# A change to a kernel

A Trainium2 kernel in raw Bass. Each change is traced through the code before it is run; then its result is given, and at the end why.

## The inputs

From the reference program:

~~~python
D_MODEL = 1024
BATCH = 1
SEQ = 256
DEPTH = 1
GDN_HEADS = 4
GDN_DK = 128
GDN_DV = 128
ML_HEADS = 4
ML_DK = 128
ML_DV = 128
CONV_WIDTH = 4
CHUNK = 64
GATE_SOFTCAP = 15.0
N_EXPERTS = 32
TOP_K = 4
D_EXPERT = 1024
SWIGLU_LIMIT = 7.0
SWIGLU_ALPHA = 1.702
EXPERT_BLOCK = 256
NORM_EPS = 1e-6
GDN_QK = GDN_HEADS * GDN_DK
GDN_V = GDN_HEADS * GDN_DV
ML_QK = ML_HEADS * ML_DK
ML_V = ML_HEADS * ML_DV
IN_WIDTHS = (GDN_QK, GDN_QK, GDN_V, GDN_V, GDN_HEADS, GDN_HEADS,
             ML_QK, ML_QK, ML_V, ML_V, ML_HEADS, ML_HEADS,
             D_MODEL, D_MODEL)
D_IN = sum(IN_WIDTHS)
SPLIT_POINTS = [int(s) for s in np.cumsum(IN_WIDTHS)[:-1]]
kernel_name = "hybrid_gdn_mlstm_moe_block"
~~~

The reference program's inputs, by name, type and shape:

~~~text
x: float32 [1, 256, 1024]
norm_mix: float32 [1, 1024]
w_in: float32 [1, 1024, 6160]
gdn_conv: float32 [1, 4, 1536]
gdn_a_log: float32 [1, 4]
gdn_dt_bias: float32 [1, 4]
gdn_norm: float32 [1, 128]
ml_conv: float32 [1, 4, 1024]
ml_b_i: float32 [1, 4]
ml_b_f: float32 [1, 4]
ml_norm: float32 [1, 512]
w_up_gdn: float32 [1, 512, 1024]
w_up_ml: float32 [1, 512, 1024]
w_out: float32 [1, 1024, 1024]
norm_ffn: float32 [1, 1024]
w_router: float32 [1, 1024, 32]
b_router: float32 [1, 32]
w_gate_up: float32 [1, 32, 1024, 2048]
b_gate_up: float32 [1, 32, 2048]
w_down: float32 [1, 32, 1024, 1024]
b_down: float32 [1, 32, 1024]
norm_final: float32 [1024]
~~~

## The kernel

This version passes the check below. Parts that the changes do not touch are left out, as marked.

~~~python
from contextlib import ExitStack
import concourse.bass as bass
from concourse import mybir
F32 = mybir.dt.float32
I32 = mybir.dt.int32
U32 = mybir.dt.uint32
ALU = mybir.AluOpType
ACT = mybir.ActivationFunctionType
AX = mybir.AxisListType
P = 128
GATE_SOFTCAP = 15.0
SWIGLU_LIMIT = 7.0
SWIGLU_ALPHA = 1.702
TOP_K = 4
NORM_EPS = 1e-6
# ... lines 16 to 21 stand in the diff
                  ml_b_i, ml_b_f, ml_norm, w_up_gdn, w_up_ml, w_out, norm_ffn, w_router,
                  b_router, w_gate_up, b_gate_up, w_down, b_down, norm_final, out):
    _, S, D = x.shape
    E = w_router.shape[2]
    FE = w_down.shape[2]
    H = gdn_a_log.shape[1]
    DH = gdn_norm.shape[1]
    T = S // P
    KC = D // P
# ... lines 31 to 37 stand in the diff
    c_ga = 4 * width
    c_gb = c_ga + H
    c_mq = c_gb + H
    c_mk, c_mv, c_mo = c_mq + width, c_mq + 2 * width, c_mq + 3 * width
    c_mi = c_mq + 4 * width
    c_gg = c_mi + 2 * H
    c_gm = c_gg + D
    PW = PIECE // KC
    in_cols = [c + PW * i for c, n in ((c_gq, 2), (c_gk, 2), (c_mq, 2), (c_mk, 2), (c_gv, 2), (c_mv, 2),
                                       (c_gz, 2), (c_mo, 2), (c_gg, 4), (c_gm, 4)) for i in range(n)]
    N_IN = len(in_cols)
    CONV_PIECES, NAT_FIRST, GATE_FIRST = 10, 10, 16
    UP_FIRST = N_IN
# ... lines 51 to 57 stand in the diff
        sems = {}
        def sem(name):
# ... lines 60 to 66 stand in the diff
        cvg = sb("cvg", [P, 3 * HC, S])
# ... lines 68 to 84 stand in the diff
        ub = lt[:, 2:4, :, :].rearrange("p h t i -> p (h t) i")
        st = ltm[:, 0:2, :, :].rearrange("p h t i -> p (h t) i")
        om = hn[:, 0, :].rearrange("p (t c) -> p t c", t=T)
        og = hn[:, 1, :].rearrange("p (t c) -> p t c", t=T)
        scr = cvm[:, 2 * HC - 2:2 * HC, :].rearrange("p a s -> p (a s)")
        ident = sb("ident", [P, P])
        triu = sb("triu", [P, P])
        striu = sb("striu", [P, P])
        ones = sb("ones", [P, P])
# ... lines 94 to 97 left out
        wsc = sb("wsc", [P, KC, 4 * H])
# ... lines 99 to 101 left out
        mnorm = sb("mnorm", [P, width])
        fnorm = sb("fnorm", [P, D])
        brt = sb("brt", [P, E])
        wr = sb("wr", [P, KC, E])
# ... lines 106 to 116 left out
        rows = sb("rows", [2 * H, S])
        arow = sb("arow", [H, S])
        cmrow = sb("cmrow", [H, S])
# ... lines 120 to 123 left out
        lg = sb("lg", [P, T, E])
# ... lines 125 to 127 left out
        g4 = sb("g4", [P, T, TOP_K])
        gsum = sb("gsum", [P, T])
        eiota = sb("eiota", [P, E])
        siota = sb("siota", [P, SLOTS])
# ... lines 132 to 144 stand in the diff
        B = [b[:, :] for b in bank] + [bank45[:, 0, :], bank45[:, 1, :], bank67[:, 0, :], bank67[:, 1, :]]
        onehot = decay[:, 0, :, :]
        weighted = decay[:, 1, :, :]
# ... lines 148 to 153 left out
        glu_u = cvm[:, 2:4, :].rearrange("p a s -> p (a s)")
        glu_s = cvm[:, 4:6, :].rearrange("p a s -> p (a s)")
        ysb = vb[:, :, :, :].rearrange("p h t i -> p (h t i)")
# ... lines 157 to 166 stand in the diff
        up_v = [w.rearrange("l (k p) c -> p (l k) c", p=P) for w in (w_up_ml, w_up_gdn)]
# ... lines 168 to 216 stand in the diff
        @block.gpsimd
        def _(pool):
            n = [0]
            def link(ins):
                n[0] += 1
                ins.then_inc(sem("pool_step"), 1)
                pool.wait_ge(sem("pool_step"), n[0])
            link(pool.memset(ident[:, :], 0.0))
            pool.affine_select(out=ident[:, :], in_=ident[:, :], compare_op=ALU.not_equal, fill=1.0, base=0,
                               pattern=[[-1, P]], channel_multiplier=1).then_inc(sem("ident_ready"), 1)
            link(pool.memset(ones[:, :], 1.0))
            pool.affine_select(out=triu[:, :], in_=ones[:, :], compare_op=ALU.is_ge, fill=0.0, base=0,
                               pattern=[[1, P]], channel_multiplier=-1).then_inc(sem("masks_ready"), 1)
            pool.affine_select(out=striu[:, :], in_=ones[:, :], compare_op=ALU.is_ge, fill=0.0, base=-1,
                               pattern=[[1, P]], channel_multiplier=-1).then_inc(sem("masks_ready"), 1)
            link(pool.memset(level[:, :, :], 0.0))
            for m, s in enumerate(LEVELS):
                v = level[:, m, :].rearrange("p (b h r) -> p b h r", h=2, r=s)[:, :, 1, :]
                link(pool.memset(v, -1.0))
                link(pool.affine_select(out=v, in_=v, compare_op=ALU.is_ge, fill=0.0, base=0,
                                        pattern=[[-2 * s, P // (2 * s)], [0, s]], channel_multiplier=1))
                pool.affine_select(out=v, in_=v, compare_op=ALU.is_ge, fill=0.0, base=s - 1,
                                   pattern=[[2 * s, P // (2 * s)], [0, s]],
                                   channel_multiplier=-1).then_inc(sem("levels_ready"), 1)
            pool.iota(eiota[:, :], [[1, E]], base=0, channel_multiplier=0,
                      allow_small_or_imprecise_dtypes=True).then_inc(sem("tables_ready"), 1)
# ... lines 243 to 254 stand in the diff
                dst = B[6 + j % 2]
                landed(pe, j)
                if 2 <= j <= CONV_PIECES + 1:
# ... lines 258 to 264 stand in the diff
                            lhs, rhs = hT[:, k, c * P:(c + 1) * P], w[:, k, :]
                        else:
                            lhs, rhs = w[:, k, c * P:(c + 1) * P], hT[:, k, :]
                        mm = pe.matmul(dst[:, c * S:(c + 1) * S], lhs, rhs, start=(k == 0), stop=(k == KC - 1))
                mm.then_inc(sem("piece_done"), 1)
            def transposes(src, banks, signal):
                for i, s in enumerate(src):
                    mm = pe.transpose(B[banks[i // 4]][:, (i % 4) * P:(i % 4 + 1) * P], s, ident[:, :])
                    if i % 4 == 3 or i == len(src) - 1:
# ... lines 274 to 289 left out
            pe.transpose(B[4][:, 0:96], prm[:, :], ident[0:96, 0:96]).then_inc(sem("prm_turned"), 1)
            for t in range(T):
                pe.wait_ge(sem("hn_ready"), t + 1)
                transposes([hn[:, t, k * P:(k + 1) * P] for k in range(KC)], [2 * t, 2 * t + 1], "h_turned")
            pe.wait_ge(sem("scal_loaded"), 32)
            pe.wait_ge(sem("hT_ready"), 2 * T)
            for t in range(T):
                for k in range(KC):
                    mm = pe.matmul(B[5][:, t * 4 * H:(t + 1) * 4 * H], hT[:, k, t * P:(t + 1) * P], wsc[:, k, :],
                                   start=(k == 0), stop=(k == KC - 1))
# ... lines 300 to 305 left out
            pe.matmul(B[5][:, 64 + 2 * H:64 + 4 * H], triu[:, :], g8[:, 1, :], start=True, stop=False,
                      skip_group_check=True)
            pe.matmul(B[5][:, 64 + 3 * H:64 + 4 * H], ones[:, :], g8[:, 0, H:2 * H], start=False, stop=True,
                      skip_group_check=True)
            pe.matmul(B[5][:, 96:96 + H], ones[:, :], g8[:, 0, 0:H], start=True, stop=True,
                      skip_group_check=True).then_inc(sem("cum_done"), 1)
            proj(2)
            pe.wait_ge(sem("row_source_ready"), 1)
            for t in range(T):
                pe.transpose(B[5][0:2 * H, 128 + t * P:128 + (t + 1) * P], rowsrc[:, t, :], ident[:, :])
            for t in range(T):
                mm = pe.transpose(B[4][0:H, 128 + t * P:128 + (t + 1) * P], acol[:, t, :], ident[:, :])
# ... lines 318 to 320 left out
            for i in range(HC):
                mm = pe.matmul(B[2 + i // 2][:, (i % 2) * S:(i % 2 + 1) * S], ones[:, :], attn[:, i, :, :],
# ... lines 323 to 325 left out
            for t in range(T):
                mm = pe.transpose(B[5][:, 480 + t * H:480 + (t + 1) * H], cmrow[:, t * P:(t + 1) * P], ident[0:H, 0:H])
            mm.then_inc(sem("runmax_turned"), 1)
            def spread(src, first, banks, signal):
                n = src.shape[0]
# ... lines 331 to 374 left out
            for h in range(H):
                pe.matmul(B[2 + h][:, 0:S], cvm[:, HC + h, 0:P], cvm[:, h, :], start=True, stop=True)
                pe.matmul(B[2 + h][:, S:S + P], cvm[:, HC + h, P:S], cvm[:, h, P:S], start=True,
# ... lines 378 to 383 left out
            pe.wait_ge(sem("conv_silu"), 3 * HC + 2 * HC)
            transposes([cvg[:, 2 * HC + h, t * P:(t + 1) * P] for h in range(H) for t in range(T)], (0, 1), "v_turned")
# ... lines 386 to 400 left out
            for t in range(T):
                for h in range(H):
                    for j in range(t + 1):
                        w = pt[:, h, t + j, :]
                        pe.matmul(B[2 + t][:, h * P:(h + 1) * P], w, mv_s[:, j, h * DH:(h + 1) * DH],
                                  start=(j == 0), stop=(j == t))
            for t in range(T):
                for h in range(H):
                    for j in range(t + 1):
                        mm = pe.matmul(B[4][:, t * H + h:t * H + h + 1], pt[:, h, t + j, :], ones[:, 0:1],
# ... lines 411 to 428 left out
            chunk_products(0, "u0_done", lambda h: (invT[:, h, 0, :], vb[:, h, 0, :]))
# ... lines 430 to 432 left out
            chunk_products(4, "o0_done", lambda h: (attn[:, h, 0, :], ua[:, h, :]))
            def lift(i):
                j = UP_FIRST + i
                landed(pe, j)
                if i == 0:
                    pe.wait_ge(sem("proj_taken"), N_IN - CONV_PIECES)
# ... lines 439 to 445 stand in the diff
                                       src[:, k, :], start=(k == 0), stop=(k == HC - 1))
                mm.then_inc(sem("piece_done"), 1)
            pe.wait_ge(sem("omT_ready"), 1)
# ... lines 449 to 454 left out
            chunk_products(0, "u1_done", lambda h: (invT[:, h, 1, :], ub[:, h, :]))
            pe.wait_ge(sem("u1_ready"), 1)
            pe.wait_ge(sem("omT_ready"), 1)
            chunk_products(2, "au_done", lambda h: (attn[:, h, 1, :], ua[:, h, :]))
            pe.wait_ge(sem("og_ready"), 1)
            transposes([og[:, t, h * P:(h + 1) * P] for h in range(H) for t in range(T)], (4, 5), "og_turned")
            pe.wait_ge(sem("ogT_ready"), 1)
            lift(2)
            lift(3)
            pe.wait_ge(sem("lift_taken"), 4)
# ... lines 465 to 471 stand in the diff
                            kk = 2 * i + k
                            mm = pe.matmul(B[2 * t + n], gate_g[:, kk, t * P:(t + 1) * P], w[:, k, n * HALF:(n + 1) * HALF],
                                           start=(kk == 0), stop=(kk == KC - 1))
                mm.then_inc(sem("piece_done"), 1)
            for t in range(T):
                pe.wait_ge(sem("h2_ready"), t + 1)
                transposes([hn[:, t, k * P:(k + 1) * P] for k in range(KC)], [4 + 2 * t, 5 + 2 * t], "h2_turned")
            pe.wait_ge(sem("h2T_ready"), 2 * T)
            pe.wait_ge(sem("tail_params"), 16 * 5)
            for k in range(KC):
                mm = pe.matmul(B[0][0:E, 0:S], wr[:, k, :], hT[:, k, :], start=(k == 0), stop=(k == KC - 1))
            mm.then_inc(sem("logitsT_done"), 1)
            pe.wait_ge(sem("logitsT_ready"), 1)
            for t in range(T):
                mm = pe.transpose(B[1][:, t * E:(t + 1) * E], eq_rows[:, t * P:(t + 1) * P], ident[0:E, 0:E])
            mm.then_inc(sem("logits_done"), 1)
# ... lines 488 to 497 stand in the diff
            mm.then_inc(sem("gates_turned"), 1)
            def gather(n):
                pe.wait_ge(sem("onehot_ready"), 2 * T * (n + 1) if isinstance(n, int) else n * (2 * T) + 2 * T)
                for b in range(2):
                    if isinstance(n, int):
# ... lines 503 to 505 left out
                    for k in range(KC // 2 * b, KC // 2 * (b + 1)):
# ... lines 507 to 510 left out
            def gate_up(n, e, local):
                pe.wait_ge(sem("xT_ready"), n * 2 + 2)
                pe.wait_ge(sem("picked_ready"), n * 2 + 2)
                if e == 0:
                    if not isinstance(n, int):
                        pe.wait_ge(sem("gu_taken"), n * 2)
                else:
                    pe.wait_ge(sem("gu_taken"), n * 2 + 1)
                for half in range(2):
                    for side in range(2):
                        at = side * FE + half * HALF
# ... lines 522 to 536 stand in the diff
                pe.wait_ge(sem("turned_copied"), n * 2)
                pe.wait_ge(sem("xT_ready"), n * 2)
                for i in range(0, 8, 2):
                    landed_in_pair(pe, n, local + i)
                    landed_in_pair(pe, n, local + i + 1)
                    for k in range(2):
                        block_ = i + k
                        col = (block_ % 4) * P + (block_ // 4) * SLOTS
# ... lines 545 to 551 stand in the diff
                                    mm.then_inc(sem("piece_done"), 1)
            def turn_act(n, e):
                pe.wait_ge(sem("act_ready"), n * 2 + (e + 1))
                for c in range(4):
                    mm = pe.transpose(B[6 + e][:, c * P:(c + 1) * P], act[:, e, c * P:(c + 1) * P], ident[:, :])
                mm.then_inc(sem("act_turned"), 1)
            def turn_weighted(n):
                pe.wait_ge(sem("weighted_ready"), n * (2 * T) + 2 * T)
                for t in range(T):
                    mm = pe.transpose(B[6][:, t * P:(t + 1) * P], weighted[:, t, :], ident[:, :])
                mm.then_inc(sem("weighted_turned"), 1)
            def scatter(n):
                pe.wait_ge(sem("y_copied"), n * 2)
                pe.wait_ge(sem("scat_ready"), n)
                for t in range(T):
                    for half in range(2):
                        mm = pe.matmul(B[2 * t + half], scat[:, t, :], ysb[:, half * HALF:(half + 1) * HALF],
# ... lines 569 to 585 stand in the diff
                pe.wait_ge(sem("onehot_ready"), n * (2 * T) + 4 * T)
                for b in (1, 0):
                    if b == 0:
                        pe.wait_ge(sem("turned_copied"), n * 2 + 1)
                    for k in range(KC // 2 * b, KC // 2 * (b + 1)):
# ... lines 591 to 593 left out
                    mm.then_inc(sem("gathered"), 1)
                pe.wait_ge(sem("xT_ready"), n * 2 + 3)
                turn_act(n, 1)
# ... lines 597 to 602 stand in the diff
                down(n, 8)
                gate_up(n, 1, 16)
# ... lines 605 to 608 left out
            pe.wait_ge(sem("scat_ready"), last)
            down(last, 0)
            pe.wait_ge(sem("y_copied"), last * 2)
            for t in range(T):
                for half in range(2):
                    mm = pe.matmul(B[2 * t + half], scat[:, t, :], ysb[:, half * HALF:(half + 1) * HALF],
                                   start=False, stop=True, skip_group_check=True)
            mm.then_inc(sem("sums_done"), 1)
        @block.vector
        def _(dve):
            steps = [0]
            def link(ins):
                steps[0] += 1
                ins.then_inc(sem("dve_step"), 1)
                dve.wait_ge(sem("dve_step"), steps[0])
            def signal(ins, name):
                ins.then_inc(sem(name), 1)
            def bc(ap, shape):
                return ap.to_broadcast(shape)
            dve.wait_ge(sem("x_squared"), T)
            link(dve.tensor_scalar(ss[:, 0:T], ss[:, 0:T], 1.0 / D, NORM_EPS, ALU.mult, ALU.add))
# ... lines 630 to 644 left out
            signal(dve.tensor_tensor(pre[:, :, :], B[5][:, 0:T * 4 * H].rearrange("p (t c) -> p t c", t=T),
                                     bc(sbias[:, :].unsqueeze(1), [P, T, 4 * H]), ALU.add), "pre_ready")
# ... lines 647 to 654 left out
            def conv(j):
                for c in range(2):
                    i = 2 * j + c
                    if i < 2 * HC:
                        dst, col, stride = cvg[:, i, :], i, 3 * HC
                    elif i < 4 * HC:
                        dst, col, stride = cvm[:, i - 2 * HC, :], 3 * HC * TAPS + i - 2 * HC, 2 * HC
                    else:
                        dst, col, stride = cvg[:, i - 2 * HC, :], i - 2 * HC, 3 * HC
                    src = B[6 + j % 2][:, c * S:(c + 1) * S]
# ... lines 665 to 723 left out
            for h in range(H):
                src = B[4 + h // 2][:, (h % 2) * S:(h % 2 + 1) * S]
# ... lines 726 to 832 left out
            dve.tensor_scalar(ss[:, :], ss[:, :], 1.0 / DH, NORM_EPS, ALU.mult, ALU.add).then_inc(sem("ml_ms_ready"), 1)
# ... lines 834 to 864 left out
            def merge_m(i):
                dve.wait_ge(sem("piece_done"), UP_FIRST + i + 1)
# ... lines 867 to 886 left out
            link(dve.tensor_tensor(og[:, 1, :], og[:, 1, :], B[2], ALU.add))
            for t in range(T):
                head_norm(og, scr, t, None, None, t * H)
            dve.tensor_scalar(ss[:, :], ss[:, :], 1.0 / DH, NORM_EPS, ALU.mult, ALU.add).then_inc(sem("gdn_ms_ready"), 1)
            dve.wait_ge(sem("gdn_root"), 1)
            link(dve.reciprocal(rstd[:, :], rstd[:, :]))
            for t in range(T):
                gated(og, t, bc(gnorm[:, :].unsqueeze(1), [P, H, DH]), z_s, "og_ready")
            for b in range(2):
                dve.wait_ge(sem("og_turned"), b + 1)
                ins = dve.tensor_copy(cvg[:, 2 * HC + 2 * b:2 * HC + 2 * b + 2, :].rearrange("p h i -> p (h i)"), B[4 + b])
# ... lines 898 to 901 left out
            for i in range(2):
                dve.wait_ge(sem("piece_done"), UP_FIRST + 2 + i + 1)
                for b in range(2):
                    at = slice(4 * i + 2 * b, 4 * i + 2 * b + 2)
                    v = gate_g[:, at, :].rearrange("p c s -> p (c s)")
                    link(dve.tensor_tensor(v, v, B[6 + b], ALU.mult))
                    ins = dve.tensor_tensor(v, v, gate_m[:, at, :].rearrange("p c s -> p (c s)"), ALU.add)
# ... lines 909 to 911 left out
            dve.wait_ge(sem("piece_done"), MOE_FIRST)
            for t in range(T):
                for n in range(2):
                    v = xs[:, t, n * HALF:(n + 1) * HALF]
                    ins = dve.tensor_tensor(v, v, B[2 * t + n], ALU.add)
# ... lines 917 to 920 left out
            dve.tensor_scalar(ss[:, 0:T], ss[:, 0:T], 1.0 / D, NORM_EPS, ALU.mult, ALU.add).then_inc(sem("ms2_ready"), 1)
# ... lines 922 to 932 left out
            dve.tensor_copy(eq_rows, B[0][0:E, 0:S]).then_inc(sem("logitsT_ready"), 1)
            dve.wait_ge(sem("logits_done"), 1)
            link(dve.tensor_tensor(lg[:, :, :], B[1][:, 0:T * E].rearrange("p (t e) -> p t e", t=T),
                                   bc(brt[:, :].unsqueeze(1), [P, T, E]), ALU.add))
            for t in range(T):
                link(dve.max(mx8[:, t, :], lg[:, t, :]))
                link(dve.max_index(ix8[:, t, :], mx8[:, t, :], lg[:, t, :]))
            link(dve.tensor_copy(ixf[:, :, :], ix8[:, :, :]))
            dve.tensor_tensor(g4[:, :, :], mx8[:, :, 0:TOP_K], bc(mx8[:, :, 0:1], [P, T, TOP_K]),
                              ALU.subtract).then_inc(sem("top_ready"), 1)
            dve.wait_ge(sem("tables_ready"), TABLES)
            for t in range(T):
# ... lines 945 to 951 stand in the diff
            link(dve.tensor_tensor(g4[:, :, :], g4[:, :, :], bc(gsum[:, :].unsqueeze(2), [P, T, TOP_K]), ALU.mult))
            for t in range(T):
                link(dve.tensor_tensor(eq[:, :, :], bc(eiota[:, :].unsqueeze(1), [P, TOP_K, E]),
# ... lines 955 to 978 stand in the diff
                        dve.tensor_scalar(onehot[:, t, e * SLOTS:(e + 1) * SLOTS], siota[:, :],
                                          posx[:, t, bass.ds(n * 2 + e, 1)], None,
                                          ALU.is_equal).then_inc(sem("onehot_ready"), 1)
            def make_weighted(n):
                for t in range(T):
                    for e in range(2):
                        dve.tensor_scalar(weighted[:, t, e * SLOTS:(e + 1) * SLOTS], siota[:, :],
                                          posx[:, t, bass.ds(n * 2 + e, 1)], gatex[:, t, bass.ds(n * 2 + e, 1)],
                                          ALU.is_equal, ALU.mult).then_inc(sem("weighted_ready"), 1)
            def make_picked(n):
                for e in range(2):
                    dve.tensor_copy(picked[:, e, :], bc(pick[:, bass.ds(n * 2 + e, 1)], [P, SLOTS])).then_inc(sem("picked_ready"), 1)
# ... lines 991 to 994 left out
            def glu(n, e, wait):
                wait()
                if not isinstance(n, int) or e:
# ... lines 998 to 1006 left out
                dve.scalar_tensor_tensor(out=glu_u, in0=glu_u, scalar=1.0, in1=glu_g, op0=ALU.add,
# ... lines 1008 to 1014 left out
            def pieces(n, local):
                return lambda: dve.wait_ge(sem("piece_done"), pieces_before(n, local))
            make_onehot(0)
            make_weighted(0)
            make_picked(0)
            take_xT(0, 0, 1)
# ... lines 1021 to 1031 stand in the diff
            take_scat(0)
            with dve.Fori(1, last) as n:
                dve.wait_ge(sem("gathered"), n * 2 + 2)
# ... lines 1035 to 1043 left out
            for t in range(T):
                for h in range(2):
                    v = xs[:, t, h * HALF:(h + 1) * HALF]
                    ins = dve.tensor_tensor(v, v, B[2 * t + h], ALU.add)
# ... lines 1048 to 1051 left out
            dve.tensor_scalar(ss[:, 0:T], ss[:, 0:T], 1.0 / D, NORM_EPS, ALU.mult, ALU.add).then_inc(sem("ms3_ready"), 1)
# ... lines 1053 to 1058 left out
        def _(se):
            rows_ = 0
            for src, name in ((gdn_conv, "l w (c p) -> (l w c) p"), (ml_conv, "l w (c p) -> (l w c) p"),
                              (norm_mix, "l (c p) -> (l c) p"), (norm_ffn, "l (c p) -> (l c) p")):
                v = src.rearrange(name, p=P)
                se.dma_start(prm[rows_:rows_ + v.shape[0], :], v).then_inc(sem("prm_loaded"), 16)
                rows_ += v.shape[0]
            se.dma_start(wsc[:, :, 0:2 * H], w_in_v[:, :, c_ga:c_ga + 2 * H]).then_inc(sem("scal_loaded"), 16)
            se.dma_start(wsc[:, :, 2 * H:4 * H], w_in_v[:, :, c_mi:c_mi + 2 * H]).then_inc(sem("scal_loaded"), 16)
            for at, src in ((sbias[:, 0:H], gdn_dt_bias), (sbias[:, 2 * H:3 * H], ml_b_i), (sbias[:, 3 * H:4 * H], ml_b_f),
                            (alog[:, :], gdn_a_log)):
                se.dma_start(at, src.rearrange("l c -> (l c)").partition_broadcast(P)).then_inc(sem("sbias_loaded"), 16)
# ... lines 1071 to 1076 left out
            se.dma_start(bgu[0:E, :], b_gate_up.rearrange("l e f -> (l e) f")).then_inc(sem("expert_bias"), 16)
# ... lines 1078 to 1092 left out
            def tap3(j):
                se.wait_ge(sem("piece_done"), j + 1)
                for c in range(2):
                    i = 2 * j + c
                    if i < 2 * HC:
                        dst, col, stride = cvg[:, i, :], i, 3 * HC
# ... lines 1099 to 1102 left out
                    at = col + (TAPS - 1) * stride
                    se.activation(dst, B[6 + j % 2][:, c * S:(c + 1) * S], ACT.Identity,
                                  scale=prmT[:, at:at + 1]).then_inc(sem("conv_tap3"), 1)
# ... lines 1106 to 1112 left out
            def square(first, n):
                se.wait_ge(sem("conv_silu"), first + HC)
# ... lines 1115 to 1136 left out
            square(HC, 2)
# ... lines 1138 to 1148 left out
            se.activation(pt[:, :, :, :].rearrange("p h b i -> p (h b i)"), pt[:, :, :, :].rearrange("p h b i -> p (h b i)"),
# ... lines 1150 to 1154 left out
            se.wait_ge(sem("conv_silu"), 4 * HC)
# ... lines 1156 to 1160 left out
            for j in range(CONV_PIECES, N_IN):
                se.wait_ge(sem("piece_done"), j + 1)
                if j < GATE_FIRST:
                    dst, func = ((mv_s, ACT.Identity), (z_s, ACT.Silu), (mo_s, ACT.Sigmoid))[(j - NAT_FIRST) // 2]
                    o = dst[:, :, (j % 2) * PW:(j % 2 + 1) * PW]
                    src = B[6 + j % 2].rearrange("p (t c) -> p t c", t=T)
                else:
                    i = j - GATE_FIRST
                    o = (gate_g if i < 4 else gate_m)[:, 2 * (i % 4):2 * (i % 4) + 2, :].rearrange("p c s -> p (c s)")
                    src, func = B[6 + j % 2], ACT.Sigmoid
                se.activation(o, src, func).then_inc(sem("proj_taken"), 1)
# ... lines 1172 to 1177 left out
            se.dma_start(bdn, b_down.rearrange("l e d -> (l e) d")).then_inc(sem("bdn_loaded"), 16)
# ... lines 1179 to 1183 left out
            def sigmoid(n, e):
                se.wait_ge(sem("glu_g_ready"), n * 2 + (e + 1))
                if isinstance(n, int):
                    if e:
                        se.wait_ge(sem("act_ready"), 1)
                else:
                    se.wait_ge(sem("act_ready"), n * 2 + e)
                se.activation(glu_s, glu_g, ACT.Sigmoid, scale=SWIGLU_ALPHA).then_inc(sem("glu_s_ready"), 1)
            def take_turned(n, e):
                se.wait_ge(sem("act_turned"), n * 2 + (e + 1))
                se.activation(actT[:, e, :], B[6 + e], ACT.Identity).then_inc(sem("turned_copied"), 1)
            def take_y(done):
# ... lines 1196 to 1207 stand in the diff
                sigmoid(n, 1)
                take_turned(n, 0)
                take_turned(n, 1)
            take_y(pieces_before(last, 8))
# ... lines 1212 to 1232 left out
~~~

## The check

Each version is built for the chip and then run in the instruction-level simulator with its race detector on. The run must end, and the outputs must be finite and agree with the reference within bounds. A version can fail by a data race, a semaphore race, a deadlock, NaN or inf, wrong values, a read of memory that it has not written, or a refusal by the build. The simulator fills memory that was never written with NaN and refuses most reads of bytes that still belong to an earlier tile.

## Change 1, to the kernel above

~~~diff
--- before.py
+++ after.py
@@ -16,6 +16,7 @@
 HALF = 512
 SLOTS = 64
 RING = 8
+EXPERT_RING = 12
 PIECE = 2048
 TAPS = 4
 def decoder_layer(nc, x, norm_mix, w_in, gdn_conv, gdn_a_log, gdn_dt_bias, gdn_norm, ml_conv,
@@ -31,7 +32,10 @@
     HC = H * DH // P
     assert DH == P and T == 2 and D == 1024 and FE == D and H == 4 and E == 32
     PAIRS = E // 2
-    ROUNDS = S // SLOTS
+    MORE = S // SLOTS - 1
+    EXTRA = 16
+    assert S * TOP_K // (SLOTS + 1) < EXTRA + 1 and EXTRA % 2 == 0
+    MOST_PAIRS = (E + EXTRA) // 2
     QS = float(DH) ** -0.5
     width = H * DH
     c_gq, c_gk, c_gv, c_gz = 0, width, 2 * width, 3 * width
@@ -51,7 +55,7 @@
     OUT_FIRST = UP_FIRST + 4
     MOE_FIRST = OUT_FIRST + 4
     PER_PAIR = 24
-    assert MOE_FIRST % RING == 0 and PER_PAIR % RING == 0
+    assert MOE_FIRST % RING == 0 and PER_PAIR % EXPERT_RING == 0
     with ExitStack() as ctx:
         def sb(name, shape, dt=F32):
             return ctx.enter_context(nc.sbuf_tensor(name, shape, dt))
@@ -60,7 +64,10 @@
             if name not in sems:
                 sems[name] = ctx.enter_context(nc.semaphore(name))
             return sems[name]
-        ring = sb("ring", [P, RING, PIECE])
+        ring = sb("ring", [P, EXPERT_RING, PIECE])
+        late = [ring[:, RING + i // 2, (i % 2) * T * width:(i % 2 + 1) * T * width] for i in range(8)]
+        rows4 = lambda v: v.rearrange("p (t c) -> p t c", t=T)
+        head4 = lambda v: v.rearrange("p (h t i) -> p h t i", h=H, t=T)
         xs = sb("xs", [P, T, D])
         hn = sb("hn", [P, T, D])
         hT = sb("hT", [P, KC, S])
@@ -68,17 +75,14 @@
         cvm = sb("cvm", [P, 2 * HC, S])
         gate_g = sb("gate_g", [P, KC, S])
         gate_m = sb("gate_m", [P, KC, S])
-        z_s = sb("z_s", [P, T, width])
-        mo_s = sb("mo_s", [P, T, width])
-        mv_s = sb("mv_s", [P, T, width])
+        z_s, mo_s, mv_s = rows4(late[0]), rows4(late[1]), rows4(late[2])
         decay = sb("decay", [P, H, T, P])
         pt = sb("pt", [P, H, 3, P])
-        lt = sb("lt", [P, H, T, P])
+        lt = head4(late[3])
         ltm = sb("ltm", [P, H, T, P])
-        inv = sb("inv", [P, H, T, P])
-        invT = sb("invT", [P, H, T, P])
-        t1 = sb("t1", [P, H, T, P])
-        attn = sb("attn", [P, H, T, P])
+        inv, invT = head4(late[4]), head4(late[5])
+        t1 = head4(late[6])
+        attn = head4(late[7])
         vb = sb("vb", [P, H, T, P])
         kd0 = sb("kd0", [P, H, P])
         ua = lt[:, 0:2, :, :].rearrange("p h t i -> p (h t) i")
@@ -132,13 +136,25 @@
         eq = sb("eq", [P, TOP_K, E])
         chosen = sb("chosen", [P, T, E])
         gates = sb("gates", [P, T, E])
-        gatesT = sb("gatesT", [E, S])
+        dead_pt = pt[:, :, :, :].rearrange("p h b i -> p (h b i)")
+        gatesT = dead_pt[0:E, 0:S]
         cnt = sb("cnt", [P, 4])
         n_pairs = sb("n_pairs", [P, 1], I32)
-        XCOLS = ROUNDS * E + 2
+        XCOLS = E + EXTRA + 2
         posx = sb("posx", [P, T, XCOLS])
         gatex = sb("gatex", [P, T, XCOLS])
         pick = sb("pick", [P, XCOLS])
+        ids = sb("ids", [1, XCOLS], I32)
+        ecol = sb("ecol", [P, 1])
+        rankT = dead_pt[0:E, S:2 * S]
+        again = sb("again", [E, MORE])
+        cntc = sb("cntc", [E, 1])
+        order = sb("order", [E, MORE])
+        totals = sb("totals", [P, MORE])
+        place = sb("place", [E, MORE, EXTRA])
+        placed = sb("placed", [E, EXTRA])
+        shift = sb("shift", [E, EXTRA])
+        half_n = sb("half_n", [P, EXTRA // 2])
         bank = [ctx.enter_context(nc.psum_tensor(f"bank{i}", [P, HALF], F32)) for i in range(4)]
         bank45 = ctx.enter_context(nc.psum_tensor("bank45", [P, 2, HALF], F32))
         bank67 = ctx.enter_context(nc.psum_tensor("bank67", [P, 2, HALF], F32))
@@ -157,10 +173,17 @@
         bdn = gate_m[0:E, KC // 2:KC, :].rearrange("p a s -> p (a s)")
         eq_rows = gate_m[0:E, 0, :]
         def landed(eng, j):
-            eng.wait_ge(sem(f"ring_full{j % RING if isinstance(j, int) else 0}"), 16 * (j // RING + 1))
+            eng.wait_ge(sem(f"ring_full{j % RING}"), 16 * (j // RING + 1))
+        BEFORE = MOE_FIRST // RING
+        def place_of(i):
+            return (RING + i) % EXPERT_RING
         def landed_in_pair(eng, n, local):
-            first = (MOE_FIRST + 2 * 8 - PER_PAIR) // RING
-            eng.wait_ge(sem(f"ring_full{local % RING}"), (n * (PER_PAIR // RING) + (first + local // RING + 1)) * 16)
+            i = local if isinstance(n, int) and n == 0 else local + 16 - PER_PAIR
+            s = place_of(i % EXPERT_RING)
+            eng.wait_ge(sem(f"ring_full{s}"),
+                        n * (PER_PAIR // EXPERT_RING * 16) + 16 * (i // EXPERT_RING + 1 + (BEFORE if s < RING else 0)))
+        def slot(n, local):
+            return place_of((local if isinstance(n, int) and n == 0 else local + 16 - PER_PAIR) % EXPERT_RING)
         def pieces_before(n, local):
             return n * PER_PAIR + (MOE_FIRST + 2 * 8 - PER_PAIR + local)
         w_in_v = w_in.rearrange("l (k p) c -> p (l k) c", p=P)
@@ -168,49 +191,58 @@
         out_v = w_out.rearrange("l (k p) c -> p (l k) c", p=P)
         gu_v = w_gate_up.rearrange("l e (k p) c -> (l e) p k c", p=P)
         dn_v = w_down.rearrange("l e (k p) c -> (l e) p k c", p=P)
-        def slot3(j, k):
-            return ring[:, j % RING, :].rearrange("p (k c) -> p k c", k=k)
+        def slot3(s, k):
+            return ring[:, s, :].rearrange("p (k c) -> p k c", k=k)
         block = ctx.enter_context(nc.Block())
         @block.sync
         def _(sp):
             sp.dma_start(xs[:, :, :], x.rearrange("b (t p) d -> p (b t) d", p=P)).then_inc(sem("x_loaded"), 16)
-            def put(j, local, src, k):
-                sp.dma_start(slot3(local, k), src).then_inc(sem(f"ring_full{local % RING}"), 16)
+            def put(s, src, k):
+                sp.dma_start(slot3(s, k), src).then_inc(sem(f"ring_full{s}"), 16)
             for j in range(MOE_FIRST):
                 if j >= RING:
                     sp.wait_ge(sem("piece_done"), j - RING + 1)
                 if j < N_IN:
-                    put(j, j, w_in_v[:, :, in_cols[j]:in_cols[j] + PW], KC)
+                    put(j % RING, w_in_v[:, :, in_cols[j]:in_cols[j] + PW], KC)
                 elif j < OUT_FIRST:
                     i = j - UP_FIRST
-                    put(j, j, up_v[i // 2][:, :, (i % 2) * HALF:(i % 2 + 1) * HALF], HC)
+                    put(j % RING, up_v[i // 2][:, :, (i % 2) * HALF:(i % 2 + 1) * HALF], HC)
                 else:
                     i = j - OUT_FIRST
-                    put(j, j, out_v[:, 2 * i:2 * i + 2, :], 2)
-            def gate_up(e, local, used):
+                    put(j % RING, out_v[:, 2 * i:2 * i + 2, :], 2)
+            def room(n, local):
+                if isinstance(n, int) and n == 0:
+                    if local < EXPERT_RING - RING:
+                        sp.wait_ge(sem("og_ready"), 1)
+                    else:
+                        sp.wait_ge(sem("piece_done"), MOE_FIRST - EXPERT_RING + local + 1)
+                else:
+                    sp.wait_ge(sem("piece_done"), pieces_before(n, local) - EXPERT_RING + 1)
+            def gate_up(n, e, local):
                 for k in range(KC):
-                    sp.wait_ge(sem("piece_done"), used(local + k))
-                    put(None, local + k, gu_v[bass.ds(e, 1), :, k, :].rearrange("e p c -> p e c"), 1)
-            def down(e0, local, used):
+                    room(n, local + k)
+                    put(slot(n, local + k), gu_v[bass.ds(e, 1), :, k, :].rearrange("e p c -> p e c"), 1)
+            def down(n, pair_of, local):
                 for i in range(8):
-                    sp.wait_ge(sem("piece_done"), used(local + i))
-                    put(None, local + i,
-                        dn_v[bass.ds(e0 + i % 2, 1), :, 2 * (i // 2):2 * (i // 2) + 2, :].rearrange("e p k c -> p (e k) c"), 2)
-            gate_up(0, 0, lambda l: MOE_FIRST + l - RING + 1)
-            gate_up(1, 8, lambda l: MOE_FIRST + l - RING + 1)
-            def pair(n, p, before):
-                used = lambda l: pieces_before(n, l) - RING + 1
-                gate_up(p * 2, 0, used)
-                down(before * 2, 8, used)
-                gate_up(p * 2 + 1, 16, used)
+                    room(n, local + i)
+                    put(slot(n, local + i),
+                        dn_v[bass.ds(pair_of[i % 2], 1), :, 2 * (i // 2):2 * (i // 2) + 2, :].rearrange("e p k c -> p (e k) c"), 2)
+            def item(i):
+                return sp.value_load(ids[0:1, bass.ds(i, 1)], min_val=0, max_val=E - 1)
+            gate_up(0, 0, 0)
+            gate_up(0, 1, 8)
             with sp.Fori(1, PAIRS) as n:
-                pair(n, n, n - 1)
-            sp.wait_ge(sem("n_pairs_ready"), 1)
-            last = sp.value_load(n_pairs[0:1, 0:1], min_val=PAIRS, max_val=PAIRS * ROUNDS)
+                gate_up(n, n * 2, 0)
+                down(n, (n * 2 - 2, n * 2 - 1), 8)
+                gate_up(n, n * 2 + 1, 16)
+            sp.wait_ge(sem("items_ready"), 1)
+            last = sp.value_load(n_pairs[0:1, 0:1], min_val=PAIRS, max_val=MOST_PAIRS)
             with sp.If(last > PAIRS):
                 with sp.Fori(PAIRS, last) as n:
-                    pair(n, n % PAIRS, (n - 1) % PAIRS)
-            down(2 * (PAIRS - 1), 0, lambda l: pieces_before(last, l) - RING + 1)
+                    gate_up(n, item(n * 2), 0)
+                    down(n, (item(n * 2 - 2), item(n * 2 - 1)), 8)
+                    gate_up(n, item(n * 2 + 1), 16)
+            down(last, (item(last * 2 - 2), item(last * 2 - 1)), 0)
             sp.wait_ge(sem("result_ready"), T)
             sp.dma_start(out.rearrange("b (t p) d -> p (b t) d", p=P), hn[:, :, :]).then_inc(sem("stored"), 16)
             sp.wait_ge(sem("stored"), 16)
@@ -243,12 +275,13 @@
             pool.iota(siota[:, :], [[1, SLOTS]], base=0, channel_multiplier=0,
                       allow_small_or_imprecise_dtypes=True).then_inc(sem("tables_ready"), 1)
             pool.wait_ge(sem("ident_ready"), 1)
-            for r in range(ROUNDS):
-                pool.tensor_copy(pick[:, r * E:(r + 1) * E], ident[:, 0:E]).then_inc(sem("tables_ready"), 1)
-            pool.memset(pick[:, ROUNDS * E:], 0.0).then_inc(sem("tables_ready"), 1)
+            pool.tensor_copy(pick[:, 0:E], ident[:, 0:E]).then_inc(sem("tables_ready"), 1)
+            pool.memset(pick[:, E:], 0.0).then_inc(sem("tables_ready"), 1)
+            pool.iota(ecol[:, :], [[1, 1]], base=0, channel_multiplier=1,
+                      allow_small_or_imprecise_dtypes=True).then_inc(sem("tables_ready"), 1)
             link(pool.memset(bgu[:, :], 0.0))
             pool.memset(prmT[:, 0:1], 0.0).then_inc(sem("bgu_zeroed"), 1)
-        TABLES = 2 + ROUNDS + 1
+        TABLES = 5
         @block.tensor
         def _(pe):
             def proj(j):
@@ -258,7 +291,7 @@
                     pe.wait_ge(sem("conv_done"), 2 * (j - 1))
                 if j >= CONV_PIECES + 2:
                     pe.wait_ge(sem("proj_taken"), j - 1 - CONV_PIECES)
-                w = slot3(j, KC)
+                w = slot3(j % RING, KC)
                 for c in range(2):
                     for k in range(KC):
                         if NAT_FIRST <= j < GATE_FIRST:
@@ -439,7 +472,7 @@
                 if i >= 1:
                     pe.wait_ge(sem("lift_taken"), i)
                 src = cvm[:, 0:HC, :] if i < 2 else cvg[:, 2 * HC:3 * HC, :]
-                w = slot3(j, HC)
+                w = slot3(j % RING, HC)
                 for c in range(4):
                     for k in range(HC):
                         mm = pe.matmul(B[6 + c // 2][:, (c % 2) * S:(c % 2 + 1) * S], w[:, k, c * P:(c + 1) * P],
@@ -465,7 +498,7 @@
             for i in range(4):
                 j = OUT_FIRST + i
                 landed(pe, j)
-                w = slot3(j, 2)
+                w = slot3(j % RING, 2)
                 for k in range(2):
                     for t in range(T):
                         for n in range(2):
@@ -488,10 +521,7 @@
             pe.wait_ge(sem("chosen_ready"), 1)
             pe.matmul(B[4][:, 0:E], striu[:, :], chosen[:, 0, :], start=True, stop=True)
             pe.matmul(B[4][:, E:2 * E], striu[:, :], chosen[:, 1, :], start=True, stop=False)
-            pe.matmul(B[4][:, E:2 * E], ones[:, :], chosen[:, 0, :], start=False, stop=True)
-            pe.matmul(B[4][:, 2 * E:3 * E], ones[:, :], chosen[:, 0, :], start=True, stop=False)
-            pe.matmul(B[4][:, 2 * E:3 * E], ones[:, :], chosen[:, 1, :], start=False,
-                      stop=True).then_inc(sem("ranks_done"), 1)
+            pe.matmul(B[4][:, E:2 * E], ones[:, :], chosen[:, 0, :], start=False, stop=True).then_inc(sem("ranks_done"), 1)
             pe.wait_ge(sem("gates_ready"), 1)
             for t in range(T):
                 mm = pe.transpose(B[5][0:E, t * P:(t + 1) * P], gates[:, t, :], ident[:, :])
@@ -522,15 +552,12 @@
                         pe.matmul(B[4 + half][side * SLOTS:(side + 1) * SLOTS, :], picked[:, e, :], bgu[:, at:at + HALF],
                                   start=True, stop=False, skip_group_check=True)
                 for k in range(KC):
-                    if isinstance(n, int):
-                        landed(pe, MOE_FIRST + local + k)
-                    else:
-                        landed_in_pair(pe, n, local + k)
+                    landed_in_pair(pe, n, local + k)
                     for half in range(2):
                         for side in range(2):
                             at = side * FE + half * HALF
                             mm = pe.matmul(B[4 + half][side * SLOTS:(side + 1) * SLOTS, :], xT[:, k, e * SLOTS:(e + 1) * SLOTS],
-                                           ring[:, (local + k) % RING, at:at + HALF], start=False, stop=(k == KC - 1),
+                                           ring[:, slot(n, local + k), at:at + HALF], start=False, stop=(k == KC - 1),
                                            skip_group_check=True)
                     mm.then_inc(sem("piece_done"), 1)
             def down(n, local):
@@ -545,7 +572,7 @@
                         for half in range(2):
                             for e in range(2):
                                 mm = pe.matmul(B[6 + half][e * SLOTS:(e + 1) * SLOTS, :], actT[:, e, col:col + SLOTS],
-                                               slot3(local + i + e, 2)[:, k, half * HALF:(half + 1) * HALF],
+                                               slot3(slot(n, local + i + e), 2)[:, k, half * HALF:(half + 1) * HALF],
                                                start=(i == 0 and k == 0), stop=(i == 6 and k == 1),
                                                skip_group_check=True)
                                 if k == 1 and half == 1:
@@ -569,17 +596,28 @@
                                        start=False, stop=False, skip_group_check=True)
                 mm.then_inc(sem("scattered"), 1)
             gather(0)
+            for t in range(T):
+                pe.transpose(B[1][0:E, t * P:(t + 1) * P], lg[:, t, :], ident[:, :])
+            for t in range(T):
+                mm = pe.matmul(B[0][0:E, 0:1], chosen[:, t, :], ones[:, 0:1], start=(t == 0), stop=(t == T - 1))
+            mm.then_inc(sem("counts_done"), 1)
+            pe.wait_ge(sem("expert_bias"), 16)
+            gate_up(0, 0, 0)
+            pe.wait_ge(sem("again_ready"), 1)
+            pe.matmul(B[0][0:E, 8:8 + MORE], striu[0:E, 0:E], again[:, :], start=True, stop=True)
+            pe.matmul(B[0][:, 16:16 + MORE], ones[0:E, :], again[:, :], start=True, stop=True).then_inc(sem("order_done"), 1)
+            gate_up(0, 1, 8)
+            pe.wait_ge(sem("placed_ready"), 1)
             pe.wait_ge(sem("gatesT_ready"), 1)
-            pe.wait_ge(sem("bdn_loaded"), 16)
-            for t in range(T):
-                for half in range(2):
-                    pe.matmul(B[2 * t + half], gatesT[:, t * P:(t + 1) * P], bdn[:, half * HALF:(half + 1) * HALF],
-                              start=True, stop=False, skip_group_check=True)
-            pe.wait_ge(sem("expert_bias"), 16)
-            pe.wait_ge(sem("n_pairs_ready"), 1)
-            last = pe.value_load(n_pairs[0:1, 0:1], min_val=PAIRS, max_val=PAIRS * ROUNDS)
-            gate_up(0, 0, 0)
-            gate_up(0, 1, 8)
+            for t in range(T):
+                pe.matmul(B[0][:, 32 + t * EXTRA:32 + (t + 1) * EXTRA], gatesT[:, t * P:(t + 1) * P], placed[:, :],
+                          start=True, stop=True)
+            for t in range(T):
+                pe.matmul(B[0][:, 64 + t * EXTRA:64 + (t + 1) * EXTRA], rankT[:, t * P:(t + 1) * P], placed[:, :],
+                          start=True, stop=False)
+                pe.matmul(B[0][:, 64 + t * EXTRA:64 + (t + 1) * EXTRA], ones[0:E, :], shift[:, :], start=False, stop=True)
+            pe.matmul(B[0][:, 96:96 + EXTRA], ecol[0:E, :].to_broadcast([E, P]), placed[:, :], start=True,
+                      stop=True).then_inc(sem("extra_done"), 1)
             turn_act(0, 0)
             pe.wait_ge(sem("turned_copied"), 1)
             def next_pair(n):
@@ -597,6 +635,13 @@
                 pe.wait_ge(sem("xT_ready"), n * 2 + 4)
                 turn_weighted(n)
             next_pair(0)
+            pe.wait_ge(sem("items_ready"), 1)
+            pe.wait_ge(sem("bdn_loaded"), 16)
+            for t in range(T):
+                for half in range(2):
+                    pe.matmul(B[2 * t + half], gatesT[:, t * P:(t + 1) * P], bdn[:, half * HALF:(half + 1) * HALF],
+                              start=True, stop=False, skip_group_check=True)
+            last = pe.value_load(n_pairs[0:1, 0:1], min_val=PAIRS, max_val=MOST_PAIRS)
             with pe.Fori(1, last) as n:
                 gate_up(n, 0, 0)
                 pe.wait_ge(sem("scat_ready"), n)
@@ -945,7 +990,7 @@
                 link(dve.tensor_tensor(eq[:, :, :], bc(eiota[:, :].unsqueeze(1), [P, TOP_K, E]),
                                        bc(ixf[:, t, 0:TOP_K].unsqueeze(2), [P, TOP_K, E]), ALU.is_equal))
                 link(dve.tensor_reduce(chosen[:, t, :], eq[:, :, :].rearrange("p j e -> p e j"), AX.X, ALU.add))
-            dve.memset(posx[:, :, ROUNDS * E:], -1.0).then_inc(sem("chosen_ready"), 1)
+            dve.memset(posx[:, :, E:], -1.0).then_inc(sem("chosen_ready"), 1)
             dve.wait_ge(sem("top_exp"), 1)
             link(dve.tensor_reduce(gsum[:, :], g4[:, :, :], AX.X, ALU.add))
             link(dve.reciprocal(gsum[:, :], gsum[:, :]))
@@ -955,24 +1000,14 @@
                                        bc(ixf[:, t, 0:TOP_K].unsqueeze(2), [P, TOP_K, E]), ALU.is_equal))
                 link(dve.tensor_tensor(eq[:, :, :], eq[:, :, :], bc(g4[:, t, :].unsqueeze(2), [P, TOP_K, E]), ALU.mult))
                 link(dve.tensor_reduce(gates[:, t, :], eq[:, :, :].rearrange("p j e -> p e j"), AX.X, ALU.add))
-            link(dve.memset(gatex[:, :, ROUNDS * E:], 0.0))
-            for r in range(ROUNDS):
-                ins = dve.tensor_copy(gatex[:, :, r * E:(r + 1) * E], gates[:, :, :])
-                if r < ROUNDS - 1:
-                    link(ins)
-            ins.then_inc(sem("gates_ready"), 1)
+            link(dve.memset(gatex[:, :, E:], 0.0))
+            dve.tensor_copy(gatex[:, :, 0:E], gates[:, :, :]).then_inc(sem("gates_ready"), 1)
             dve.wait_ge(sem("chosen_ready"), 1)
             dve.wait_ge(sem("ranks_done"), 1)
             link(dve.scalar_tensor_tensor(out=lg[:, :, :], in0=B[4][:, 0:T * E].rearrange("p (t e) -> p t e", t=T),
                                           scalar=1.0, in1=chosen[:, :, :], op0=ALU.add, op1=ALU.mult))
-            for r in range(ROUNDS):
-                link(dve.tensor_scalar(posx[:, :, r * E:(r + 1) * E], lg[:, :, :], -1.0 - r * SLOTS, None, ALU.add))
-            link(dve.tensor_reduce(cnt[:, 0:1], B[4][:, 2 * E:3 * E], AX.X, ALU.max))
-            for r in range(1, ROUNDS):
-                link(dve.tensor_scalar(cnt[:, r:r + 1], cnt[:, 0:1], float(r * SLOTS), None, ALU.is_gt))
-            link(dve.tensor_reduce(cnt[:, 0:1], cnt[:, 1:ROUNDS], AX.X, ALU.add))
-            dve.tensor_scalar(n_pairs[:, :], cnt[:, 0:1], float(PAIRS), float(PAIRS), ALU.mult,
-                              ALU.add).then_inc(sem("n_pairs_ready"), 1)
+            link(dve.tensor_scalar(posx[:, :, 0:E], lg[:, :, :], -1.0, None, ALU.add))
+            dve.wait_ge(sem("gates_ready"), 1)
             def make_onehot(n):
                 for t in range(T):
                     for e in range(2):
@@ -1021,11 +1056,47 @@
             take_xT(0, 1, 2)
             dve.wait_ge(sem("gates_turned"), 1)
             dve.tensor_copy(gatesT[:, :], B[5][0:E, 0:S]).then_inc(sem("gatesT_ready"), 1)
-            dve.wait_ge(sem("n_pairs_ready"), 1)
-            last = dve.value_load(n_pairs[0:1, 0:1], min_val=PAIRS, max_val=PAIRS * ROUNDS)
+            dve.wait_ge(sem("counts_done"), 1)
+            link(dve.tensor_copy(rankT[:, :], B[1][0:E, 0:S]))
+            link(dve.tensor_copy(cntc[:, :], B[0][0:E, 0:1]))
+            for r in range(MORE):
+                ins = dve.tensor_scalar(again[:, r:r + 1], cntc[:, :], float((r + 1) * SLOTS), None, ALU.is_gt)
+                if r < MORE - 1:
+                    link(ins)
+            ins.then_inc(sem("again_ready"), 1)
             make_onehot(1)
             glu(0, 0, lambda: dve.wait_ge(sem("piece_done"), MOE_FIRST + 8))
+            dve.wait_ge(sem("order_done"), 1)
+            link(dve.tensor_copy(order[:, :], B[0][0:E, 8:8 + MORE]))
+            link(dve.tensor_copy(totals[:, :], B[0][:, 16:16 + MORE]))
+            for r in range(MORE):
+                for q in range(r):
+                    link(dve.tensor_tensor(order[:, r:r + 1], order[:, r:r + 1], totals[0:E, q:q + 1], ALU.add))
+            for r in range(MORE):
+                link(dve.tensor_scalar(place[:, r, :], eiota[0:E, 0:EXTRA], order[:, r:r + 1], again[:, r:r + 1],
+                                       ALU.is_equal, ALU.mult))
+            link(dve.tensor_reduce(placed[:, :], place[:, :, :].rearrange("p r k -> p k r"), AX.X, ALU.add))
+            link(dve.tensor_scalar(shift[:, :], place[:, 0, :], -float(SLOTS), None, ALU.mult))
+            for r in range(1, MORE):
+                ins = dve.scalar_tensor_tensor(out=shift[:, :], in0=place[:, r, :], scalar=-float((r + 1) * SLOTS),
+                                               in1=shift[:, :], op0=ALU.mult, op1=ALU.add)
+                if r < MORE - 1:
+                    link(ins)
+            ins.then_inc(sem("placed_ready"), 1)
+            link(dve.tensor_reduce(cnt[:, 0:1], totals[:, :], AX.X, ALU.add))
+            link(dve.tensor_scalar(half_n[:, :], eiota[:, 0:EXTRA // 2], 2.0, cnt[:, 0:1], ALU.mult, ALU.is_lt))
+            link(dve.tensor_reduce(cnt[:, 1:2], half_n[:, :], AX.X, ALU.add))
+            link(dve.tensor_scalar(n_pairs[:, :], cnt[:, 1:2], float(PAIRS), None, ALU.add))
             glu(0, 1, lambda: dve.wait_ge(sem("piece_done"), MOE_FIRST + 16))
+            dve.wait_ge(sem("extra_done"), 1)
+            x3 = lambda at: B[0][:, at:at + T * EXTRA].rearrange("p (t k) -> p t k", t=T)
+            link(dve.tensor_copy(gatex[:, :, E:E + EXTRA], x3(32)))
+            link(dve.tensor_scalar(posx[:, :, E:E + EXTRA], x3(64), -1.0, None, ALU.add))
+            link(dve.tensor_copy(pick[0:E, E:E + EXTRA], placed[:, :]))
+            link(dve.tensor_copy(ids[:, 0:E], eiota[0:1, :]))
+            dve.tensor_copy(ids[:, E:E + EXTRA], B[0][0:1, 96:96 + EXTRA]).then_inc(sem("items_ready"), 1)
+            dve.wait_ge(sem("items_ready"), 1)
+            last = dve.value_load(n_pairs[0:1, 0:1], min_val=PAIRS, max_val=MOST_PAIRS)
             make_picked(1)
             take_xT(1, 1, 3)
             take_xT(1, 0, 4)
@@ -1196,12 +1267,12 @@
                 se.wait_ge(sem("piece_done"), done)
                 for half in range(2):
                     se.activation(ysb[:, half * HALF:(half + 1) * HALF], B[6 + half], ACT.Identity).then_inc(sem("y_copied"), 1)
-            se.wait_ge(sem("n_pairs_ready"), 1)
-            last = se.value_load(n_pairs[0:1, 0:1], min_val=PAIRS, max_val=PAIRS * ROUNDS)
             sigmoid(0, 0)
+            sigmoid(0, 1)
             take_turned(0, 0)
-            sigmoid(0, 1)
             take_turned(0, 1)
+            se.wait_ge(sem("items_ready"), 1)
+            last = se.value_load(n_pairs[0:1, 0:1], min_val=PAIRS, max_val=MOST_PAIRS)
             with se.Fori(1, last) as n:
                 sigmoid(n, 0)
                 take_y(pieces_before(n, 16))
~~~

### Trace

1. Hunks in order.
 - Constants: `EXPERT_RING = 12`; `ROUNDS` gives way to `MORE` = 3, `EXTRA` = 16, `MOST_PAIRS` = 24.
 - `ring` grows to 12 slots. `z_s, mo_s, mv_s, lt, inv, invT, t1, attn` become views of slots 8 to 11.
 - `gatesT` and `rankT` become views of `pt`. `XCOLS` = 50. New small tables: `ids`, `ecol`, `again`, `cntc`, `order`, `totals`, `place`, `placed`, `shift`, `half_n`.
 - `landed`, `place_of`, `landed_in_pair`, `slot`: new ring arithmetic on the `ring_full` semaphores.
 - Sync: `room` waits on `og_ready` or `piece_done`; expert ids come from `ids`; `items_ready` replaces `n_pairs_ready`.
 - Pool: shorter `pick`, new `ecol`, `TABLES = 5`.
 - Tensor: the total counts leave B[4]. After `gather(0)` come products in B[0] and B[1]. The bias products and the `gatesT_ready` wait move later.
 - Vector: the extra-item tables, `items_ready`, and a later `last`.
 - Scalar: `sigmoid(0, 1)` goes before `take_turned(0, 0)`, and `last` is loaded later.

2. SBUF space. The ring adds 4 slots of 8192 B, which is 32768 B. The eight removed tensors are 1024 floats each, again 32768 B. The small tables add little, while `gatesT` and the old long `posx`, `gatex` and `pick` shrink. No growth of note.

3. Ring numbers. `N_IN` = 24, `OUT_FIRST` = 28, `MOE_FIRST` = 32, `BEFORE` = 4. Pair 0 local 0 gives slot (8+0)%12 = 8, local 4 gives slot 0, local 12 gives slot 8 again. Waits: slot 8 local 0 needs 16, slot 0 local 4 needs 16*(0+1+4) = 80, slot 8 local 12 needs 32. Slot 0 had 4 earlier fills, so 80 is right. For n = 1, local 0: i = -8, -8%12 = 4, slot (8+4)%12 = 0, i//12 = -1, wait = 32 + 16*(-1+1+4) = 96, the sixth fill. Slot 0 was filled at pieces 0, 8, 16, 24 and 36, and piece 48 is the sixth. The count fits.

4. Is a slot freed before its refill? Local 4 waits `piece_done` 32-12+4+1 = 25, and slot 0 last held piece 24. Local 12 waits 33, and slot 8 held piece 32. For n = 1, local 0: `pieces_before` = 48, wait 37, slot 0 held piece 36. All are covered.

5. Slots 8 to 11 overlay the mixer's buffers, and locals 0 to 3 wait `og_ready` 1. Could that be met after t = 0, with `z_s` still to be read for t = 1? `gated` is left out. The tensor queue, however, transposes `og[:, t, ...]` for both t after the same wait of 1, which fits one signal on the last t. The readers of `attn`, `invT` and `ua` end with `au_done`, which precedes `og_ready`. The printed lines show no fault.

6. `gatesT` and `rankT` lie in `pt`, last read by tensor products for B[2+t] and B[4] long before the router. Their width of 2*256 fits within 3*4*128 = 1536 columns. Nothing else printed writes `pt` afterwards.

7. Extra items. `counts_done`: `chosen` as [128, 32] against `ones[:, 0:1]` gives [32, 1], legal. `again` is [32, 3], `placed` [32, 16], and products with K = 32 all start at partition 0. The last Vector lookahead can index n*2+1 = 49, inside `XCOLS` = 50. Groups in B[0] are opened and closed one after the other, each on its own columns, so a later start does not lose an open sum.

8. B[0] and B[1] as scratch against the sums. The bias products with `start=True` on B[0] to B[3] come after `pe.wait_ge(sem("items_ready"), 1)`, and that increment rides on the last vector read of B[0]. `rankT` was copied from B[1] earlier on the same vector queue, with a link. Closed.

9. The moved wait. The removed block had `pe.wait_ge(sem("gatesT_ready"), 1)` ahead of `gate_up(0, 0, 0)`. It guarded more than `gatesT`: the gates were transposed by `pe.transpose(B[5][0:E, t * P:(t + 1) * P], gates[:, t, :], ...)`, and the vector engine reads B[5] in `dve.tensor_copy(gatesT[:, :], B[5][0:E, 0:S])`. What now holds the first overwrite of B[5]?

10. The tensor queue after `gather(0)`: transposes into B[1], counts in B[0], wait `expert_bias` 16 (a DMA), then `gate_up(0, 0, 0)`. That waits `xT_ready` 2 and `picked_ready` 2. With e == 0 and integer n there is no `gu_taken` wait. It then writes `B[4 + half][side * SLOTS:(side + 1) * SLOTS, :]` with `start=True`; half = 1 is B[5], side 0 is partitions 0 to 63, all 512 columns. No other wait stands before this write; `landed_in_pair` comes after it and concerns DMA only.

11. The vector queue: `make_picked(0)`, `take_xT(0, 0, 1)`, `take_xT(0, 1, 2)`, wait `gates_turned`, then the copy from B[5], signalling `gatesT_ready`. Both counts that `gate_up` needs are reached before this copy. `xT_ready` 2 cannot cover it, because the copy follows `take_xT(0, 1, 2)`. The bodies of `take_xT` are left out, but no increment inside them can order an instruction issued later.

12. Does `again_ready` or the new `gatesT_ready` wait help? `again_ready` stands after `gate_up(0, 0, 0)`, and `gatesT_ready` after `gate_up(0, 1, 8)`. Both come after the overwrite. So the PE write of B[5], partitions 0 to 31, columns 0 to 255, and the vector read of the same bytes are unordered. The Trainium skill's page on PSUM says that two engines on one bank and quadrant at once raise a collision and need a semaphore between them. If the write lands first, the gates are also wrong.

13. Remaining order, for deadlock. The tensor queue waits `placed_ready` after `gate_up(0, 1, 8)`, and vector signals it before `glu(0, 1)`. `extra_done` is issued before `turn_act(0, 0)`. Scalar's `sigmoid(0, 1)` ahead of `take_turned(0, 0)` matches the order shown for the loop. The `items_ready` waits follow work that vector can reach. No cycle in the printed lines.

14. Weighing. The ring, the overlay and the B[0] scratch hold. The fault is the dropped order between the vector read of B[5] and the first bias product of `gate_up(0, 0, 0)`. It is present on every run, before any loop over pairs, and the race detector should report it first. Wrong values would only be a consequence.

Verdict before the run: it fails with a data race (chance of passing: 5 in 100).

### Result

The version failed with a data race.

~~~text
PsumBankConflict: PSUM bank conflict (core 0): PE WRITE(bank45) and the earlier DVE READ(bank45) both use PSUM bank 5, partitions 0-31, and nothing orders them: the earlier instruction is DVE instruction #273 and engine PE is only synchronized with DVE instructions through #272.
Prior Instruction I-2728 : DVE TensorCopy wait:S[gates_turned]>=1 out=[dt.float32@pt_set:[[1536, 32], [1, 256]]] in=[dt.float32@bank45_set+512:[[1024, 32], [1, 256]]]  update:S[gatesT_ready]++1
Current Instruction I-1755 :  PE Matmult out=[dt.float32@bank45_set+512:[[1024, 64], [1, 512]]] in=[dt.float32@bgu_set+512:[[2048, 128], [1, 512]], dt.float32@decay_set+768:[[1024, 128], [1, 64]]] start_tensor_calc=True stop_tensor_calc=False tile_size=(128, 64) tile_position=(0, 0) 
~~~

## Trying a fix

Steps 9 to 12 found it. DVE #273 is the `gatesT_ready` copy; PE knows only through #272, likely the end of `take_xT(0, 1, 2)`. The half 1, side 0 bias product overwrites B[5]. The `gatesT_ready` wait must precede `gate_up(0, 0, 0)`, so it is moved there.

~~~diff
--- before.py
+++ after.py
@@ -603,4 +603,5 @@
             mm.then_inc(sem("counts_done"), 1)
             pe.wait_ge(sem("expert_bias"), 16)
+            pe.wait_ge(sem("gatesT_ready"), 1)
             gate_up(0, 0, 0)
             pe.wait_ge(sem("again_ready"), 1)
@@ -609,5 +610,4 @@
             gate_up(0, 1, 8)
             pe.wait_ge(sem("placed_ready"), 1)
-            pe.wait_ge(sem("gatesT_ready"), 1)
             for t in range(T):
                 pe.matmul(B[0][:, 32 + t * EXTRA:32 + (t + 1) * EXTRA], gatesT[:, t * P:(t + 1) * P], placed[:, :],
~~~

The copy signals `gatesT_ready` when it has read B[5], so the first bias product cannot start before that. The copy needs only `gates_turned` and earlier vector work, all fed before the new wait, so no cycle arises. Later products that read `gatesT` stay behind the same wait on the tensor queue. No space or count changes. The remaining risk is a hidden fault in the ring overlay, the B[0] scratch or the item loop. Chance of passing: 82 in 100.

The patched version passed the check.

The pass confirms that the moved wait closes the reported pair and that no further fault stops the simulator; the patched version was not run on a chip. The patch cures the fault and keeps the change. It gives up the overlap of the copy with the two `B[4]` bias products, which could have run first. That `take_xT(0, 1, 2)` ends in DVE #272 stays a guess at a left-out body. No other printed place needs mending.

## Why change 1 failed

The rule that decides is that two engines which use one bank and quadrant of PSUM must be ordered, as the Trainium skill's page on PSUM states. Before the change `pe.wait_ge(sem("gatesT_ready"), 1)` stood ahead of both expert products and protected the bank being read as well as `gatesT`.

By that page a chip can be harmed too: an overlap raises a collision and spoils the read, and a write that lands first replaces the gates.

The trace in hindsight. The trace's forecast was right, and its steps 9 to 12 decided it. Step 14 says "the first bias product of `gate_up(0, 0, 0)`"; with `half` as the outer loop the first two write `B[4]`, and the reported one, with `bgu_set+512`, is the third. The ring counts of steps 3 and 4 recount correctly: 80, 32, 96, and 25, 33, 37. Steps 5 and 6 rest on left-out lines for the last mixer reads and for `og_ready`; step 11 leans on the unseen body of `take_xT`. The patched version's pass settles, for the simulator and the inputs of that run, the overlay, the ring arithmetic and the absence of a deadlock.

To carry over. When a change moves a semaphore wait together with the consumer it names, check what else the wait ordered, which is all that the signalling instruction and the work it completes after read and wrote. Here the copy that fills `gatesT` also frees partitions 0 to 31 of PSUM bank 5, so this wait, or another that covers the copy, must stand ahead of the tensor engine's next write there.
